# Projection weights, pages and the conv half's output weights moved into the attention pool, with earlier output-projection staging and a new filler schedule

A Trainium2 kernel in Tile, reviewed for correctness before it was run.

## The reference

~~~python
import jax, jax.numpy as jnp
from jax import lax
import numpy as np
D_MODEL = 1024
BATCH = 1
SEQ = 1024
DEPTH = 1
N_META = 16
D_MIX = D_MODEL
HEAD_DIM = 64
D_ATTN = D_MIX // 2
N_ATTN_HEADS = D_ATTN // HEAD_DIM
D_CONV = D_MIX - D_ATTN
N_CONV_GROUPS = D_CONV // HEAD_DIM
CONV_WIDTH = 3
D_FF = 4 * D_MODEL
Q_BLOCK = 128
EPS = 1e-5
NEG_INF = -1e30
D_IN_PROJ = 3 * D_ATTN + N_ATTN_HEADS + 3 * D_CONV
kernel_name = "hymba_fox_shortconv_block"
def rms_norm(x, g):
    xf = x.astype(jnp.float32)
    y = xf * lax.rsqrt(jnp.mean(xf * xf, axis=-1, keepdims=True) + EPS)
    return (y * g.astype(jnp.float32)).astype(x.dtype)
def head_rms_norm(y, n_groups, g):
    b, l, c = y.shape
    yf = y.astype(jnp.float32).reshape(b, l, n_groups, c // n_groups)
    yf = yf * lax.rsqrt(jnp.mean(yf * yf, axis=-1, keepdims=True) + EPS)
    return (yf.reshape(b, l, c) * g.astype(jnp.float32)).astype(y.dtype)
def forgetting_attention(q, k, v, log_f):
    L = q.shape[1]
    cum = jnp.cumsum(log_f.astype(jnp.float32), axis=1).transpose(0, 2, 1)
    scale = HEAD_DIM ** -0.5
    n_blocks = (L - N_META) // Q_BLOCK
    bounds = [(0, N_META)] + [(N_META + i * Q_BLOCK, N_META + (i + 1) * Q_BLOCK)
                              for i in range(n_blocks)]
    outs = []
    for lo, hi in bounds:
        qb, kb, vb = q[:, lo:hi], k[:, :hi], v[:, :hi]
        s = jnp.einsum('bqhd,bkhd->bhqk', qb, kb,
                       preferred_element_type=jnp.float32) * scale
        decay = cum[:, :, lo:hi, None] - cum[:, :, None, :hi]
        causal = jnp.arange(hi)[None, :] <= jnp.arange(lo, hi)[:, None]
        s = jnp.where(causal, s + decay, NEG_INF)
        p = jax.nn.softmax(s, axis=-1)
        outs.append(jnp.einsum('bhqk,bkhd->bqhd', p.astype(vb.dtype), vb))
    return jnp.concatenate(outs, axis=1)
def causal_depthwise_conv(u, w):
    L = u.shape[1]
    up = jnp.pad(u, ((0, 0), (CONV_WIDTH - 1, 0), (0, 0)))
    y = w[0] * up[:, 0:L]
    for kk in range(1, CONV_WIDTH):
        y = y + w[kk] * up[:, kk:kk + L]
    return y
def setup_inputs(seed: int = 0) -> dict:
    key = jax.random.key(seed)
    ks = jax.random.split(key, 14)
    f32 = jnp.float32
    x = jax.random.normal(ks[0], (BATCH, SEQ, D_MODEL), f32)
    meta_tokens = jax.random.normal(ks[1], (N_META, D_MODEL), f32)
    norm_mix_g = 1.0 + 0.02 * jax.random.normal(ks[2], (DEPTH, D_MODEL), f32)
    w_in = jax.random.normal(ks[3], (DEPTH, D_MODEL, D_IN_PROJ), f32) * D_MODEL ** -0.5
    b_f = (jnp.linspace(1.0, 6.0, N_ATTN_HEADS, dtype=f32)[None, :]
           + 0.1 * jax.random.normal(ks[4], (DEPTH, N_ATTN_HEADS), f32))
    conv_w = jax.random.normal(ks[5], (DEPTH, CONV_WIDTH, D_CONV), f32) * CONV_WIDTH ** -0.5
    out_norm_g = 1.0 + 0.02 * jax.random.normal(ks[6], (DEPTH, D_MIX), f32)
    w_out = jax.random.normal(ks[7], (DEPTH, D_MIX, D_MODEL), f32) * D_MIX ** -0.5
    norm_mlp_g = 1.0 + 0.02 * jax.random.normal(ks[8], (DEPTH, D_MODEL), f32)
    w_ff1 = jax.random.normal(ks[9], (DEPTH, D_MODEL, D_FF), f32) * D_MODEL ** -0.5
    w_ff2 = jax.random.normal(ks[10], (DEPTH, D_FF, D_MODEL), f32) * D_FF ** -0.5
    final_norm_g = 1.0 + 0.02 * jax.random.normal(ks[11], (D_MODEL,), f32)
    return {"x": x, "meta_tokens": meta_tokens, "norm_mix_g": norm_mix_g, "w_in": w_in,
            "b_f": b_f, "conv_w": conv_w, "out_norm_g": out_norm_g, "w_out": w_out,
            "norm_mlp_g": norm_mlp_g, "w_ff1": w_ff1, "w_ff2": w_ff2,
            "final_norm_g": final_norm_g}
def reference(x, meta_tokens, norm_mix_g, w_in, b_f, conv_w, out_norm_g, w_out,
              norm_mlp_g, w_ff1, w_ff2, final_norm_g):
    B = x.shape[0]
    meta = jnp.broadcast_to(meta_tokens.astype(x.dtype)[None], (B, N_META, D_MODEL))
    h = jnp.concatenate([meta, x], axis=1)
    L = h.shape[1]
    split_at = [D_ATTN, 2 * D_ATTN, 3 * D_ATTN, 3 * D_ATTN + N_ATTN_HEADS,
                3 * D_ATTN + N_ATTN_HEADS + D_CONV, 3 * D_ATTN + N_ATTN_HEADS + 2 * D_CONV]
    for layer in range(DEPTH):
        xn = rms_norm(h, norm_mix_g[layer])
        proj = jnp.einsum('bld,de->ble', xn, w_in[layer])
        q, k, v, f_logit, b_gate, c_gate, u = jnp.split(proj, split_at, axis=-1)
        log_f = jax.nn.log_sigmoid(f_logit.astype(jnp.float32) + b_f[layer].astype(jnp.float32))
        hs = (B, L, N_ATTN_HEADS, HEAD_DIM)
        y_attn = forgetting_attention(q.reshape(hs), k.reshape(hs), v.reshape(hs), log_f)
        y_attn = y_attn.reshape(B, L, D_ATTN)
        y_conv = b_gate * causal_depthwise_conv(c_gate * u, conv_w[layer].astype(u.dtype))
        y = jnp.concatenate([head_rms_norm(y_attn, N_ATTN_HEADS, out_norm_g[layer, :D_ATTN]),
                             head_rms_norm(y_conv, N_CONV_GROUPS, out_norm_g[layer, D_ATTN:])],
                            axis=-1)
        h = h + jnp.einsum('ble,ed->bld', y, w_out[layer])
        hn = rms_norm(h, norm_mlp_g[layer])
        a = jnp.square(jax.nn.relu(jnp.einsum('bld,df->blf', hn, w_ff1[layer])))
        h = h + jnp.einsum('blf,fd->bld', a, w_ff2[layer])
    h = rms_norm(h, final_norm_g)
    return h[:, N_META:]
_drawn_inputs = setup_inputs
def setup_inputs(seed=0):
    import zlib
    import numpy as np
    out = dict(_drawn_inputs(seed))
    spreads = {}
    factors = {'out_norm_g': 3.647, 'norm_mlp_g': 3.935, 'final_norm_g': 2.827}
    for name, (base, spread) in spreads.items():
        noise = np.random.default_rng([zlib.crc32(name.encode()), seed]).standard_normal(out[name].shape)
        drawn = base * np.exp(spread * noise) if base else spread * noise
        out[name] = __import__('jax').numpy.asarray(drawn.astype(out[name].dtype))
    for name, factor in factors.items():
        out[name] = (out[name] * factor).astype(out[name].dtype)
    return out
~~~

## The kernel before

This version passed the check below.

Parts that the change does not touch are left out, as marked.

~~~python
from collections import deque
from contextlib import ExitStack
from functools import partial
from itertools import chain, cycle
import concourse.bass as bass
import concourse.tile as tile
from concourse import mybir
from concourse.masks import make_identity
from concourse._compat import with_exitstack
F32 = mybir.dt.float32
F32R = mybir.dt.float32r
BF16 = mybir.dt.bfloat16
AF = mybir.ActivationFunctionType
ALU = mybir.AluOpType
AX = mybir.AxisListType
PSUM = bass.MemoryType.PSUM
DRAM = bass.MemoryType.DRAM
P = 128
EPS = 1e-5
NEG = -1e30
BANKS = {"S": 1, "tr": 2, "mm": 2, "pv": 1}
START = 14.0
QUOTA0 = [3.14, 3.29, 4.03, 4.17, 4.31, 5.26, 5.0, 2.8]
QUOTA1 = [1.3, 2.0, 2.0, 1.7, 1.5, 1.9, 0.4, 2.0]
SHARE = 0.8
BACKLOG = 1
SKIP = 4
LN_EXP_SET = 6
POOL_WV = (4, 6)
def r32(ap):
    return ap.bitcast(F32)
@with_exitstack
def hymba_block(
    ctx: ExitStack,
    tc: tile.TileContext,
    x, meta_tokens, norm_mix_g, w_in, b_f, conv_w, out_norm_g, w_out,
    norm_mlp_g, w_ff1, w_ff2, final_norm_g, out,
):
    nc = tc.nc
    T, D = x.shape[1], x.shape[2]
    NM = meta_tokens.shape[0]
    L = T + NM
    NT = T // P
    KD = D // P
    NH = b_f.shape[1]
    HD = 64
    DA = NH * HD
    DC = conv_w.shape[2]
    NP = NH // 2
    NC = DC // P
    FF = w_ff1.shape[2]
    NF = FF // P
    CV, CF, CB = 2 * DA, 3 * DA, 3 * DA + NH
    CC, CU = CB + DC, CB + 2 * DC
    NK = NT + 1
    LAST = L - NT * P
    SCALE = HD ** -0.5
    KPAD = 4
    TAIL = 32 + NM
    xf, wi = x[0], w_in[0]
    wo, w1, w2 = w_out[0], w_ff1[0], w_ff2[0]
    nc.scalar.add_instruction(mybir.InstLoadActFuncSet(
        name=nc.get_next_instruction_name(), act_func_set_id=LN_EXP_SET, ins=[], outs=[]))
    const = ctx.enter_context(tc.tile_pool(name="const", bufs=1))
    small = ctx.enter_context(tc.tile_pool(name="small", bufs=4))
    scr = ctx.enter_context(tc.tile_pool(name="scr", bufs=1, space=DRAM))
    ident = const.tile([P, P], F32, name="ident")
    make_identity(nc, ident)
    identb = const.tile([P, P], BF16, name="identb")
    nc.vector.tensor_copy(identb, ident)
    maskb = const.tile([P, P + KPAD], BF16, name="maskb")
    nc.gpsimd.memset(maskb, 0.0)
    nc.gpsimd.affine_select(
        out=maskb, in_=maskb, compare_op=ALU.is_ge, fill=NEG, base=0,
        pattern=[[-1, P + KPAD]], channel_multiplier=1,
    )
    bones = const.tile([P, P], F32R, name="bones")
# ... lines 78 to 80 left out
    epsc = const.tile([P, 1], F32, name="epsc")
    nc.vector.memset(epsc, EPS)
    onec = const.tile([P, 1], F32, name="onec")
    nc.vector.memset(onec, 1.0)
    og = const.tile([P, KD], F32, name="og")
    cw = const.tile([P, 3, NC], F32, name="cw")
    bfb = const.tile([P, NH], F32, name="bfb")
    ORDERED = [False]
    def pe(ins):
        return tc.keep_in_program_order(ins) if ORDERED[0] else ins
    FIRST = [True]
    def pin(ins):
        return tc.keep_in_program_order(ins) if FIRST[0] else ins
    def low(hi, lo, src, eng=None):
        pin((eng or nc.vector).tensor_tensor(out=lo, in0=src, in1=r32(hi), op=ALU.subtract))
    def split(hi, lo, src, eng=None):
        pin(nc.scalar.copy(hi, src))
        low(hi, lo, src, eng)
# ... lines 99 to 101 left out
    def rstd(ss, n, rows=P):
        v = small.tile([P, 1], F32, name="rs_v")[:rows]
        r = small.tile([P, 1], F32, name="rs_r")[:rows]
        t = small.tile([P, 1], F32, name="rs_t")[:rows]
# ... lines 106 to 110 left out
    def gain(pool, src, tag):
        g = pool.tile([P, D], F32, name=tag, bufs=1)
        pin(nc.sync.dma_start(g, src.broadcast_to([P, D])))
        return g
    q_scr = scr.tile([NP, 2, P, T], F32, name="q_scr")
    k_scr = scr.tile([NP, 2, P, L], F32, name="k_scr")
    v_scr = scr.tile([L, NH, 2, HD], F32, name="v_scr")
    qrow = scr.tile([NH, 4, T], F32, name="qrow")
    krow = scr.tile([NH, 4, L], F32, name="krow")
    y_att = [scr.tile([NP - 1, P, 512], F32, name=f"y_att{c}") for c in range(2)]
    y_conv = [scr.tile([NC, P, 512], F32, name=f"y_conv{c}") for c in range(2)]
    h_scr, r_scr = ([scr.tile([P, NT // 2, D], F32, name=f"{n}_scr{i}") for i in range(2)] for n in "hr")
    a_scr = [scr.tile([7, 2, P, T // 2], F32, name=f"a_scr{q}") for q in range(NF // 4)]
    proj = ExitStack()
    rp = proj.enter_context(tc.tile_pool(name="rp", bufs=1, reuse_waits="tile"))
    psum1 = ExitStack()
    pp = psum1.enter_context(tc.tile_pool(name="pp", bufs=2, space=PSUM, reuse_waits="tile"))
    xh = rp.tile([P, KD, L], F32R, name="xh")
    xl = rp.tile([P, KD, L], F32R, name="xl")
    def bank(tag):
        return pp.tile([P, 512], F32, name=tag, tag=tag, bufs=BANKS[tag])
    early = ExitStack()
    ep = early.enter_context(tc.tile_pool(name="ep", bufs=1, side="right", reuse_waits="tile"))
    NV = DA + NH
    wvh = ep.tile([P, KD, NV], F32R, name="wvh")
    wvl = ep.tile([P, KD, NV], F32R, name="wvl")
    tokens = [(xf[t * P:(t + 1) * P], P, NM + t * P) for t in range(NT)] + [(meta_tokens, NM, 0)]
    xts = []
    def load_tokens():
        src, rows, col = tokens[len(xts)]
        xt = ep.tile([P, D], F32, name="xt", bufs=3)[:rows]
# ... lines 142 to 146 left out
    def load_wv():
        k = len(wvr)
        wvr.append(ep.tile([P, NV], F32, name="wvr", bufs=KD))
# ... lines 150 to 158 left out
    crow = ep.tile([NH, 2, L], F32, name="crow")
# ... lines 160 to 166 left out
    zt = ep.tile([P, NK, NH], F32, name="zt")
    nc.vector.memset(zt, 0.0)
    def norm(n):
        xt, rows, col = xts[n]
        xn = ep.tile([P, D], F32, name="xn", bufs=2)[:rows]
        ss = small.tile([P, 1], F32, name="ss")[:rows]
# ... lines 173 to 179 left out
    def turn(n, xn):
        _, rows, col = xts[n]
        for g in range(2):
# ... lines 183 to 187 left out
            split(xh[:, 4 * g:4 * g + 4, col:col + rows], xl[:, 4 * g:4 * g + 4, col:col + rows], psv)
    def mm3(ps, wh, wl, mh, ml, n):
        for k in range(n):
            pe(nc.tensor.matmul(ps, wh(k), mh(k), start=(k == 0), stop=False))
            pe(nc.tensor.matmul(ps, wh(k), ml(k), start=False, stop=False))
            pe(nc.tensor.matmul(ps, wl(k), mh(k), start=False, stop=(k == n - 1)))
    def value_tile(n):
        _, rows, c0 = xts[n]
        both = pp.tile([P, 3, 512], F32, name="S", bufs=BANKS["S"]) if n % 2 else None
        cut = ((0, 256), (256, NV - 256))
        cols, terms = rows, ((xh, wvh), (xh, wvl), (xl, wvh))
        if rows < P:
            cols = TAIL
            xm = ep.tile([P, KD, TAIL], F32R, name="xm")
# ... lines 202 to 212 left out
        vt = ep.tile([P, NH, 2, HD], F32R, name="vt", bufs=2)[:rows]
        for half in range(2):
            hs = slice(half * NH // 2, (half + 1) * NH // 2)
            v = ps[half]
            if rows < P:
                v = ep.tile([rows, NV - 256], F32, name="vm")[:, :cut[half][1]]
# ... lines 219 to 221 left out
            if half:
                nc.vector.tensor_tensor(out=zt[:rows, n], in0=v[:, 256:], in1=bfb[:rows], op=ALU.add)
        nc.sync.dma_start(v_scr[c0:c0 + rows], r32(vt))
    def split_wv(*ks):
        for k in ks:
            split(wvh[:, k], wvl[:, k], wvr[k], nc.gpsimd if k in POOL_WV else None)
    xn = norm(0)
    split_wv(0, 1)
    turn(0, xn)
    split_wv(2)
    xn = norm(1)
    split_wv(*range(3, KD))
    FIRST[0] = False
    for n in range(NK):
# ... lines 236 to 238 left out
        if n + 2 < NK:
            xn = norm(n + 2)
            if n + 3 < NK:
                load_tokens()
    lf = rp.tile([P, NK, NH], F32, name="lf")
# ... lines 244 to 246 left out
    nc.vector.scalar_tensor_tensor(out=lf, in0=zt, scalar=0.0, in1=lf, op0=ALU.min, op1=ALU.subtract)
    early.close()
    ap = ExitStack()
    at = ap.enter_context(tc.tile_pool(name="at", bufs=1, side="right", reuse_waits="tile"))
    def row():
        return at.tile([P, L], F32, name="pr", bufs=3)[:NH]
# ... lines 253 to 265 left out
    chi, clo = row(), row()
    split(chi.bitcast(F32R), clo.bitcast(F32R), cum)
    for j, c in enumerate((chi, clo)):
        nc.sync.dma_start(krow[:, j], c)
        nc.sync.dma_start(qrow[:, 2 + j], c[:, NM:])
    def load_cols(c0):
        wh = rp.tile([P, KD, P], F32R, name="wh", bufs=2)
        wl = rp.tile([P, KD, P], F32R, name="wl", bufs=2)
        for g in range(2):
            ks = slice(g * (KD // 2), (g + 1) * (KD // 2))
            raw = rp.tile([P, KD // 2, P], F32, name="wr", bufs=2)
            nc.sync.dma_start(raw, wi[ks.start * P:ks.stop * P, c0:c0 + P].rearrange("(k p) c -> p k c", p=P))
            split(wh[:, ks], wl[:, ks], raw, nc.gpsimd)
        return wh, wl
    def chunks(lo, n, parts):
        step = -(-n // parts)
        step += step % 2
        return [(lo + i, min(step, n - i)) for i in range(0, n, step)]
    pages = ExitStack()
    pt = pages.enter_context(tc.tile_pool(name="pt", bufs=1, reuse_waits="tile"))
    turns = cycle((pt, rp))
    def page(st):
        if "pool" not in st:
            st["pool"] = next(turns)
        return st["pool"].tile([P, L], F32, name="pg", bufs=2)
    pending = deque()
    y3 = {}
    def head_norm(src, kt, c, e2=None):
        st = {}
        s = src[:, c * 512:(c + 1) * 512]
        def squares():
            sq = st["sq"] = at.tile([P, 512], F32, name="n_sq", bufs=1)
            nc.scalar.activation(sq, s, AF.Square)
            st["sh"] = at.tile([P, 512], F32R, name="n_sh", bufs=1)
            st["sl"] = at.tile([P, 512], F32R, name="n_sl", bufs=1)
            split(st["sh"], st["sl"], sq, nc.gpsimd)
        def scaled():
            ps = bank("mm")
            pe(nc.tensor.matmul(ps, bones, st["sh"], start=True, stop=False))
            pe(nc.tensor.matmul(ps, bones, st["sl"], start=False, stop=e2 is None))
            for t in range(4 if e2 is not None else 0):
                w = e2[:, t].rearrange("p a b -> p (a b)")
                pe(nc.tensor.matmul(ps[:, t * P:(t + 1) * P], w, ident, start=False, stop=t == 3))
            r = st["sq"]
            nc.scalar.activation(r, ps, AF.Ln, bias=epsc if e2 is None else 0.0, scale=1.0 / HD)
            nc.scalar.activation(r, r, AF.Exp, scale=-0.5)
            y = at.tile([P, 512], F32, name="n_y", bufs=1)
            nc.vector.scalar_tensor_tensor(
                out=y, in0=s, scalar=og[:, kt:kt + 1], in1=r, op0=ALU.mult, op1=ALU.mult)
            if kt < NP - 1:
                nc.sync.dma_start(y_att[c][kt], y)
            elif kt < NP:
                split(y3["h"][:, c * 512:(c + 1) * 512], y3["l"][:, c * 512:(c + 1) * 512], y)
            else:
                nc.sync.dma_start(y_conv[c][kt - NP], y)
        return [squares, scaled]
    def q_group(p):
        st = {}
        def evac(ps, t0, n):
            if not st:
                st["h"], st["l"] = page(st), page(st)
            o = slice(t0 - NM, t0 - NM + n)
            hi = st["h"][:, o].bitcast(F32R)
            nc.scalar.mul(hi, ps, SCALE)
            nc.vector.scalar_tensor_tensor(
                out=st["l"][:, o].bitcast(F32R), in0=ps, scalar=SCALE, in1=r32(hi), op0=ALU.mult, op1=ALU.subtract)
        def done():
            nc.sync.dma_start(q_scr[p, 0], st["h"][:, :T])
            nc.sync.dma_start(q_scr[p, 1], st["l"][:, :T])
        return p * P, chunks(NM, T, 2), evac, done
    def k_group(p):
        st = {}
        def evac(ps, t0, n):
            if not st:
                st["h"], st["l"] = page(st), page(st)
            o = slice(t0, t0 + n)
            split(st["h"][:, o].bitcast(F32R), st["l"][:, o].bitcast(F32R), ps)
        def done():
            nc.sync.dma_start(k_scr[p, 0], st["h"])
            nc.sync.dma_start(k_scr[p, 1], st["l"])
        return DA + p * P, chunks(0, L, 3), evac, done
    def conv_groups(ct):
        st = {}
        p0 = NM - 2
        ch = chunks(p0, T + 2, 3)
        def evac_c(ps, t0, n):
            if not st:
                st["cu"] = page(st)
            nc.scalar.copy(st["cu"][:, t0 - p0:t0 - p0 + n], ps)
        def evac_u(ps, t0, n):
            cu = st["cu"][:, t0 - p0:t0 - p0 + n]
            nc.vector.tensor_tensor(out=cu, in0=ps, in1=cu, op=ALU.mult)
        def taps():
            cu = st["cu"]
            st["y"] = yc = page(st)[:, :T]
            nc.vector.tensor_scalar(yc, cu[:, 0:T], cw[:, 0, ct:ct + 1], None, op0=ALU.mult)
            for j in (1, 2):
                nc.vector.scalar_tensor_tensor(
                    out=yc, in0=cu[:, j:j + T], scalar=cw[:, j, ct:ct + 1], in1=yc, op0=ALU.mult, op1=ALU.add)
        def evac_b(ps, t0, n):
            s = st["y"][:, t0 - NM:t0 - NM + n]
            nc.vector.tensor_tensor(out=s, in0=ps, in1=s, op=ALU.mult)
        def norm():
            (a, b), (c, d) = head_norm(st["y"], NP + ct, 0), head_norm(st["y"], NP + ct, 1)
            def middle():
                b()
                c()
            pending.extend([a, middle, d])
        return [(CC + ct * P, ch, evac_c, None), (CU + ct * P, ch, evac_u, taps),
                (CB + ct * P, chunks(NM, T, 2), evac_b, norm)]
    def project(groups):
        w = load_cols(groups[0][0]) if groups else None
        for g, (_, ch, evac, done) in enumerate(groups):
            wh, wl = w
            for i, (t0, n) in enumerate(ch):
                ts = slice(t0, t0 + n)
                ps = bank("mm")[:, :n]
                if i == 0 and g + 1 < len(groups):
                    w = load_cols(groups[g + 1][0])
                for k in range(KD):
                    for a, (x_, y_) in enumerate(((wh, xh), (wh, xl), (wl, xh))):
                        pe(nc.tensor.matmul(ps, x_[:, k], y_[:, k, ts], start=k == 0 and a == 0,
                                            stop=k == KD - 1 and a == 2))
                        yield n / 2400
                evac(ps, t0, n)
            if done:
                done()
    def values(p):
        vhl = at.tile([P, NT, 2, 2, HD], F32R, name="vhl", bufs=2)
        src = v_scr[:NT * P, 2 * p:2 * p + 2].rearrange("t a b c -> t (a b c)")
        nc.sync.dma_start(r32(vhl).rearrange("p k a b c -> p k (a b c)"), src.rearrange("(a b) c -> b a c", b=P))
        return vhl
    def tail_values(h):
        vt = at.tile([TAIL, NT // 2, 2, HD], F32R, name="vtail", bufs=2)
        nc.gpsimd.memset(r32(vt), 0.0)
        src = v_scr[2 * P:, h].rearrange("t b c -> t (b c)")
        for r in (0, TAIL - NM):
            dst = r32(vt[r:r + NM]).rearrange("p q b c -> p q (b c)")
            n = NT // 2 - 1
            rows = src[:n * 2 * P].rearrange("(a b) c -> b a c", b=2 * P)
            nc.sync.dma_start(dst[:, :n], rows[:NM])
            nc.sync.dma_start(dst[:, n], src[n * 2 * P:])
        return vt
    def stacks(h):
        p, j = divmod(h, 2)
        js = slice(j * HD, (j + 1) * HD)
        ka = at.tile([P, L + KPAD], F32R, name="ka", bufs=2)
        kb = at.tile([P, L + KPAD], F32R, name="kb", bufs=2)
        qa = at.tile([P, T], F32R, name="qa", bufs=2)
        qb = at.tile([P, T], F32R, name="qb", bufs=2)
        for dst, src in ((qa[:HD], q_scr[p, 0, js]), (ka[:HD, :L], k_scr[p, 0, js]),
                         (qa[HD:], q_scr[p, 1, js]), (ka[HD:, :L], k_scr[p, 0, js]),
                         (qb[:HD], q_scr[p, 0, js]), (kb[:HD, :L], k_scr[p, 1, js]),
                         (qb[HD:HD + 4], qrow[h]), (kb[HD:HD + 4, :L], krow[h])):
            nc.sync.dma_start(r32(dst), src)
        nc.gpsimd.memset(r32(ka[:, L:]), 0.0)
        nc.gpsimd.memset(r32(kb[:HD + 4, L:]), 0.0)
        return qa, qb, ka, kb
    GT = 4
    tails = [const.tile([TAIL, 2 * P], F32R, name=f"tail{i}") for i in range(2)]
    for t in tails:
        nc.vector.memset(r32(t), 0.0)
    def scores(i, st, s):
# ... lines 429 to 436 left out
        ps = pp.tile([P, 3, 512], F32, name="S", bufs=BANKS["S"])
        for c in range(nch):
# ... lines 439 to 441 left out
            pe(nc.tensor.matmul(ps[:, c, :w], qb[:HD + 4, qs], kb[:HD + 4, ks], start=False, stop=not last))
            if last:
                pe(nc.tensor.matmul(ps[:, c, v - P - pad:v], identb, maskb[:, :P + pad], start=False, stop=True))
        ps = ps[:, :nch, :v]
        nm = small.tile([P, 1], F32, name="nm")
        nc.vector.tensor_reduce(nm, ps, axis=AX.XY, op=ALU.max, negate=True)
        pr = at.tile([P, L + KPAD], F32, name="pr", bufs=3)
        if n < nb * P:
            nc.gpsimd.memset(pr[:, n:nb * P], 0.0)
        nc.scalar.activation(
            pr[:, :n + pad].rearrange("p (a b) -> p a b", b=v), ps, AF.Exp, bias=nm, accum_out=s)
        return pr
    def transposed(i, pr, ph, pl):
        nb = 2 * (i // 2) + 2
        e = i % 2
        es = slice(e * P, (e + 1) * P)
        for g in range(len(ph)):
            a = min(GT, nb - g * GT)
            ps = bank("tr").rearrange("p (a b) -> p a b", b=P)[:, :a]
            for jj in range(a):
                kt = g * GT + jj
                pe(nc.tensor.transpose(ps[:, jj], pr[:, kt * P:(kt + 1) * P], ident))
            split(ph[g][:, :a, es], pl[g][:, :a, es], ps)
    def transposed_tail(i, pr, tail):
        ps = bank("tr")[:NM, :P]
        pe(nc.tensor.transpose(ps, pr[:, (i + 1) * P:(i + 1) * P + NM], ident))
        split(tail[:NM, P:], tail[TAIL - NM:, P:], ps)
    def weighted(j, qb, vhl, vt, ph, pl, tail, o):
        nb = 2 * qb + 2
        ps = bank("pv")[:, :2 * P]
        for kt in range(nb):
            g, jj = divmod(kt, GT)
            v = vhl[:, kt, j].rearrange("p a b -> p (a b)")
            pe(nc.tensor.matmul(ps, v, ph[g][:, jj], start=(kt == 0), stop=False))
            pe(nc.tensor.matmul(ps, v, pl[g][:, jj], start=False, stop=False))
        pe(nc.tensor.matmul(ps, vt[:, qb].rearrange("p a b -> p (a b)"), tail, start=False, stop=True))
        mine, other = slice(j * HD, (j + 1) * HD), slice((1 - j) * HD, (2 - j) * HD)
        ob = o[mine, qb * 2 * P:(qb + 1) * 2 * P]
        nc.scalar.copy(ob, ps[other])
        nc.vector.tensor_tensor(out=ob, in0=ps[mine], in1=ob, op=ALU.add)
    def attention_norm(p, c):
        ts = slice(4 * c, 4 * c + 4)
        se = at.tile([P, 4, 2], F32, name="se", bufs=1)
        nc.vector.tensor_scalar(se, sums[p][:, ts], HD * EPS, None, op0=ALU.mult)
        e2 = at.tile([P, 4, 2, HD], F32, name="e2", bufs=1)
        both = [t.unsqueeze(3).broadcast_to([P, 4, 2, HD]) for t in (se, sums[p][:, ts])]
        nc.gpsimd.tensor_tensor(out=e2, in0=both[0], in1=both[1], op=ALU.mult)
        pending.extend(head_norm(o[p], p, c, e2))
    after = {}
    opool, wcpool, ahead = ExitStack(), ExitStack(), ExitStack()
    def load_wo(k, wh, wl):
        for c in range(2):
            cs = slice(c * 512, (c + 1) * 512)
            raw = after["op"].tile([P, 512], F32, name="raw", bufs=2)
            pe(nc.sync.dma_start(raw, wo[k * P:(k + 1) * P, cs]))
            split(wh[:, cs], wl[:, cs], raw)
        return wh, wl
    def y_rows(src, t):
        c, r = divmod(t * P, 512)
        return src[c][:, :, r:r + P].rearrange("k p c -> p k c")
    def split_y(raw, n, eng=nc.gpsimd):
        yh = after["op"].tile([P, 4, P], F32R, name="yh", bufs=2)
        yl = after["op"].tile([P, 4, P], F32R, name="yl", bufs=2)
        split(yh[:, :n], yl[:, :n], raw, eng)
        return yh, yl
    def load_y(src, t, n):
        raw = after["op"].tile([P, 512], F32, name="raw", bufs=2).rearrange("p (k c) -> p k c", c=P)[:, :n]
        pe(nc.sync.dma_start(raw, y_rows(src, t)))
        return split_y(raw, n)
    def wo_ahead():
        pages.close()
        tw = ahead.enter_context(tc.tile_pool(name="tw", bufs=1, side="right", reuse_waits="tile"))
        raws = after["raws"] = [tw.tile([P, D], F32, name=f"ahead{k}") for k in range(NC - 1)]
        y = after["y0"] = tw.tile([P, NC, P], F32, name="y0")
        nc.sync.dma_start(y, y_rows(y_conv, 0))
        for k in range(NC - 1):
            nc.sync.dma_start(raws[k], wo[(NP + k) * P:(NP + k + 1) * P])
    def out_begin():
        while pending:
            pending.popleft()()
        proj.close()
        op = after["op"] = opool.enter_context(tc.tile_pool(name="op", bufs=1, reuse_waits="tile"))
        y3["h"] = op.tile([P, T], F32R, name="y3h")
        y3["l"] = op.tile([P, T], F32R, name="y3l")
        after["wa"] = [[op.tile([P, D], F32R, name=f"wa{i}{k}") for i in range(2)] for k in range(NP)]
        wc = wcpool.enter_context(tc.tile_pool(name="wc", bufs=1, reuse_waits="tile"))
        w = [[wc.tile([P, D], F32R, name=f"wc{i}{k}") for i in range(2)] for k in range(NC)]
        y = split_y(after["y0"], NC)
        for k in range(NC - 1):
            split(*w[k], after["raws"][k])
        load_wo(NP + NC - 1, *w[NC - 1])
        after["wc"], after["y"] = w, y
    def row_tile():
        return after["op"].tile([P, D], F32, name="h2", bufs=3)
    def h_rows(t):
        return h_scr[t // 4][:, t % 4]
    def out_conv():
        w, y = (after[n] for n in ("wc", "y"))
        for _ in range(SKIP):
            yield 1.8
        kept = None
        for t in range(NT):
            ts = slice(t * P, (t + 1) * P)
            row = row_tile()
            pe(nc.sync.dma_start(row, xf[ts]))
            yh, yl = y
            for c in range(2):
                cs = slice(c * 512, (c + 1) * 512)
                ps = bank("mm")
                for k in range(NC):
                    for a, (y_, w_) in enumerate(((yh, w[k][0]), (yh, w[k][1]), (yl, w[k][0]))):
                        pe(nc.tensor.matmul(ps, y_[:, k], w_[:, cs], start=k == 0 and a == 0,
                                            stop=k == NC - 1 and a == 2))
                        yield 512 / 2400
                if t == c == 0:
                    ahead.close()
                if c == 0 and t == NT - 1:
                    raw = after["raw1"] = after["op"].tile([P, NP - 1, P], F32, name="raw1")
                    pe(nc.sync.dma_start(raw, y_rows(y_att, NT // 2)))
                elif c == 0:
                    y = load_y(y_conv, t + 1, NC)
                elif c and t == NT - 2:
                    after["y"] = [load_y(y_att, 0, NP - 1)]
                elif c and 0 < t <= NP:
                    load_wo(t - 1, *after["wa"][t - 1])
                nc.vector.tensor_tensor(out=row[:, cs], in0=ps, in1=row[:, cs], op=ALU.add)
            if kept:
                nc.sync.dma_start(*kept)
            kept = h_rows(t), row
        after["kept"] = kept
    for _ in project([q_group(0), k_group(0)]):
        pass
    c = [conv_groups(ct) for ct in range(NC)]
    q_last, k_last = q_group(NP - 1), k_group(NP - 1)
    def q_done():
        q_last[3]()
        wo_ahead()
    def k_done():
        k_last[3]()
        out_begin()
    groups = [q_group(1), k_group(1), *c[0], *c[1], q_group(2), k_group(2), *c[2], *c[3],
              (*q_last[:3], q_done), (*k_last[:3], k_done)]
    filler = chain(project(groups), out_conv())
    def fill(us):
        while us > 0:
            us -= next(filler, us)
    slots = [(h, i) for h in range(NH) for i in range(NT)]
    st, vhl, vt = {0: stacks(0)}, {0: values(0)}, {0: tail_values(0)}
    o = {p: at.tile([P, T], F32, name="opair", bufs=2) for p in range(1)}
    sums = {p: at.tile([P, NT, 2], F32, name="sums", bufs=2) for p in range(1)}
    ORDERED[0] = True
    fill(START)
    pr = scores(0, st[0], sums[0][:, 0, 0:1])
    late = None
    for t, (h, i) in enumerate(slots):
        p, j = divmod(h, 2)
        if i % 2 == 0:
            ng = -(-(i + 2) // GT)
            ph = [at.tile([P, GT, 2 * P], F32R, name="pth", bufs=3) for _ in range(ng)]
            pl = [at.tile([P, GT, 2 * P], F32R, name="ptl", bufs=3) for _ in range(ng)]
# ... lines 602 to 604 left out
        if t + 1 < len(slots):
            h1, i1 = slots[t + 1]
            p1, j1 = divmod(h1, 2)
            if p1 not in o:
                o[p1] = at.tile([P, T], F32, name="opair", bufs=2)
                sums[p1] = at.tile([P, NT, 2], F32, name="sums", bufs=2)
            pr = scores(i1, st[h1], sums[p1][:, i1, j1:j1 + 1])
        quota = (QUOTA1 if "op" in after else QUOTA0)[i]
        fill(quota * SHARE)
        if late:
            late()
            late = None
        if i % 2:
            transposed_tail(i, done_pr, tail)
            late = partial(weighted, j, i // 2, vhl[p], vt[h], ph, pl, tail, o[p])
            if i % 4 == 3 and j:
                def late(f=late, p=p, c=i // 4):
                    f()
                    attention_norm(p, c)
        if pending and (i % 2 == 0 or len(pending) > BACKLOG):
            pending.popleft()()
        if i == 5 and h + 1 < NH:
            st[h + 1] = stacks(h + 1)
            vt[h + 1] = tail_values(h + 1)
            if j:
                vhl[p + 1] = values(p + 1)
        fill(quota * (1 - SHARE))
    late()
    while pending:
        fill(4.0)
        pending.popleft()()
    for _ in filler:
        pass
    ap.close()
    psum1.close()
    HT, HK, HD2 = T // 2, KD // 2, D // 2
    NPAIR = NF // 2
    FIRST[0] = True
    wcpool.close()
    xs, tmp, fw_, pw_ = (ExitStack() for _ in range(4))
    bx = xs.enter_context(tc.tile_pool(name="bx", bufs=1, side="right", reuse_waits="tile"))
    os = tmp.enter_context(tc.tile_pool(name="os", bufs=1, side="right", reuse_waits="tile"))
    pw = pw_.enter_context(tc.tile_pool(name="pw", bufs=3, space=PSUM, reuse_waits="tile"))
    pa = pw_.enter_context(tc.tile_pool(name="pa", bufs=2, space=PSUM, reuse_waits="tile"))
    def wide():
        return pw.tile([P, D], F32, name="wide", tag="wide", bufs=3)
    def pair(pool, shape, tag, bufs=1):
        return [pool.tile(shape, F32R, name=f"{tag}{i}", bufs=bufs) for i in "hl"]
# ... lines 653 to 656 left out
    def dma(out, src):
        return pin(nc.sync.dma_start(out, src))
    def add(out, a, b, eng=nc.vector):
        pin(eng.tensor_tensor(out=out, in0=a, in1=b, op=ALU.add))
# ... lines 661 to 664 left out
    def copy(out, src):
        pin(nc.scalar.copy(out, src))
    xa, xb, xc = (pair(bx, [P, KD, HT], n) for n in ("xa", "xb", "xc"))
    xd = pair(bx, [P, HK, HT], "xd")
    tform = {"b11": half(xa, 0), "b21": half(xa, 1), "t1": half(xb, 0), "t4": half(xb, 1),
             "t2": half(xc, 0), "t3": half(xc, 1), "b22": xd}
    TOK = [0, 4, 1, 5, 2, 3, 6, 7]
    rows, ys_, yraw = {}, {0: after["y"][0]}, {1: after["raw1"]}
    def fetch_y(i):
        if i < NT:
            raw = after["op"].tile([P, 512], F32, name="raw", bufs=2)[:, :(NP - 1) * P]
            yraw[i] = raw.rearrange("p (k c) -> p k c", c=P)
            dma(yraw[i], y_rows(y_att, TOK[i]))
    def split_rows(i):
        if i < NT:
            ys_[TOK[i]] = split_y(yraw.pop(i), NP - 1, nc.vector)
    def fetch_row(i):
        if i < NT:
            t = TOK[i]
            rows[t] = row_tile()
# ... lines 685 to 692 left out
    def rest_of(row, g, dst, gap=()):
        ss = small.tile([P, 1], F32, name="ss")
        act(dst, row, AF.Square, accum_out=ss)
        v = small.tile([P, 1], F32, name="rs_v")
        r = small.tile([P, 1], F32, name="rs_r")
        t = small.tile([P, 1], F32, name="rs_t")
# ... lines 699 to 718 left out
    def row_done(i, gap=()):
        row = rows[TOK[i]]
        add(row, pss.pop(i), row)
        hn[i] = os.tile([P, D], F32, name="hn", bufs=2)
# ... lines 723 to 732 left out
    def first_hi(i):
        j, ts = token_cols(i)
        copy(xa[0][:, :, ts], turned[i])
        xr[j] = os.tile([P, KD, P], F32, name="xr", bufs=2)
# ... lines 737 to 740 left out
    def other(j):
        if j not in xt:
            xt[j] = os.tile([P, KD, P], F32, name="xt", bufs=1)
# ... lines 744 to 766 left out
    AHEAD = 3
    fw = fw_.enter_context(tc.tile_pool(name="fw", bufs=1, side="right", reuse_waits="tile"))
    tops, top_raw = [], deque()
    def top_load():
        n, j = divmod(len(tops) + len(top_raw), 2)
        if n < AHEAD:
            top_raw.append(fw.tile([P, HK, P], F32, name="w1t", bufs=2))
# ... lines 774 to 811 left out
    wr1 = mlp.enter_context(tc.tile_pool(name="wr1", bufs=1, reuse_waits="tile"))
    wf1 = mlp.enter_context(tc.tile_pool(name="wf1", bufs=1, reuse_waits="tile"))
    cvp = mlp.enter_context(tc.tile_pool(name="cvp", bufs=1, reuse_waits="tile"))
    apools, form = [], {}
    def acc(n=1):
        return [p2.tile([P, 512], F32, name="acc", tag="acc", bufs=8) for _ in range(n)]
    def product(w, m, ps=None):
        if ps is None:
            ps, = acc()
# ... lines 821 to 824 left out
    class Hidden:
        def __init__(self, n):
            self.n, self.made = n, n < AHEAD
            self.cv = cvp.tile([P, 2, HT], F32, name="cv", bufs=3)
        def blocks(self):
            pool = apools[(self.n + 1) % len(apools)]
            self.ac = pool.tile([P, 4, HT], F32, name="ac", bufs=1)
            self.sm = pool.tile([P, 3, HT], F32, name="sm", bufs=1)
        def p1(self, w, ps=None):
            copy(self.cv[:, 0], product(w, tform["b11"], ps))
        def p2(self, w, ps=None):
            self.b2 = product(w, tform["b21"], ps)
        def block0(self, out):
# ... lines 838 to 872 left out
    def w1_load(n):
        form["raw"] = wr1.tile([P, KD, 2, P], F32, name="w1r", bufs=1)
        dma(form["raw"].rearrange("p k a c -> p k (a c)"),
            w1[:, 2 * n * P:2 * (n + 1) * P].rearrange("(k p) c -> p k c", p=P))
    def w1_sums(eng=nc.gpsimd, which=range(4)):
        a11, a12, a21, a22 = (form["raw"][:, j * HK:(j + 1) * HK, i] for i in range(2) for j in range(2))
        if 0 in which:
            form["sums"] = wr1.tile([P, 4, HK, P], F32, name="w1s", bufs=1)
# ... lines 881 to 897 left out
    def ahead_1(n):
        bank = pa.tile([P, 512], F32, name="ahead", tag="ahead", bufs=2)
        hid[n].ps = product(tops[2 * n], tform["b11"], bank)
    def ahead_2(n):
        bank = pa.tile([P, 512], F32, name="ahead", tag="ahead", bufs=2)
# ... lines 903 to 949 left out
    p2 = ctx.enter_context(tc.tile_pool(name="p2", bufs=8, space=PSUM, reuse_waits="tile"))
    turn_a22.append(mlp.enter_context(tc.tile_pool(name="wa2", bufs=1, reuse_waits="tile")))
    apools.append(mlp.enter_context(tc.tile_pool(name="ac1", bufs=1, reuse_waits="tile")))
    apools.append(xs.enter_context(tc.tile_pool(name="ac2", bufs=1, side="right", reuse_waits="tile")))
    A_FORM = {1: 0, 7: 1, 2: 2, 4: 3, 5: 4, 6: 5, 3: 6}
    ORDER = (1, 2, 3, 5, 6, 7, 4)
    NQ = NPAIR // 2
# ... lines 957 to 963 left out
    def load_ahead(i):
        raw = wr1.tile([P, KD, 2, P], F32, name="w1r", bufs=1).rearrange("p (a k) c d -> p a k (c d)", a=4)
# ... lines 966 to 977 left out
    def load(i, pool, n_ar, n_w):
        p, q = steps[i]
        raw = pool.tile([P, 2, HT], F32, name="ar", bufs=n_ar)
        dma(raw, a_scr[q][A_FORM[p]].rearrange("i p c -> p i c"))
        w = None
        if p in (2, 4):
            w = pool.tile([P, 2, HD2], F32, name="w2r", bufs=n_w)
# ... lines 985 to 992 left out
        loaded[i] = raw, w
    def cast(i, pool, bufs):
        p, q = steps[i]
        raw, m = loaded.pop(i)
# ... lines 997 to 1014 left out
    for n in range(NPAIR):
# ... lines 1016 to 1020 left out
        if n == NPAIR - 1:
            s1 = s1_.enter_context(tc.tile_pool(name="s1", bufs=1, side="right", reuse_waits="tile"))
# ... lines 1023 to 1078 left out
        h.squares(2)
    def second(banks, forms, first, last, tts=range(NH2)):
        for tt in tts:
            for f, (w, m) in enumerate(forms):
# ... lines 1083 to 1091 left out
    right = [ctx.enter_context(tc.tile_pool(name=n, bufs=1, side="right", reuse_waits="tile")) for n in ("sr", "r11", "sp")]
    raws, r11, sp = right
    res["11"] = {q: r11.tile([P, 2, HD2], F32, name=f"w11_{q}") for q in [*range(2, NQ), 0, 1]}
# ... lines 1095 to 1101 left out
    op2 = ctx.enter_context(tc.tile_pool(name="op2", bufs=1, reuse_waits="tile"))
    vp = ctx.enter_context(tc.tile_pool(name="vp", bufs=1, reuse_waits="tile"))
    r2 = rpool.enter_context(tc.tile_pool(name="r2", bufs=1, reuse_waits="tile"))
    for n in ("22", "12"):
        res[n] = [r2.tile([P, 2, HD2], F32, name=f"w{n}_{q}") for q in range(NQ)]
    ht = [[op2.tile([P, D], F32, name=f"ht{i}{tt}") for tt in range(NH2)] for i in range(2)]
    v = [vp.tile([P, HD2], F32, name=f"v{tt}") for tt in range(NH2)]
# ... lines 1109 to 1112 left out
    def first_rows(tt):
        o = op2.tile([P, D], F32, name="orow", bufs=2)
# ... lines 1115 to 1121 left out
    def last_rows(tt):
        ss, row = sst[tt], ht[1][tt]
        o = ht[0][tt]
        s2 = small.tile([P, 1], F32, name="ss")
        w = small.tile([P, 1], F32, name="rs_v")
        r = small.tile([P, 1], F32, name="rs_r")
        t = small.tile([P, 1], F32, name="rs_t")
# ... lines 1129 to 1139 left out
    def done(p, b, tt):
# ... lines 1141 to 1152 left out
        elif p == 7:
# ... lines 1154 to 1156 left out
            ss = sst[tt] = op2.tile([P, 3], F32, name=f"ss{tt}")
            act(v[tt], h1[:, hi], AF.Square, accum_out=ss[:, 0:1])
    for i in range(2, len(steps)):
        p, q = steps[i]
        if i + 2 < len(steps):
            if steps[i + 2] == (4, NQ - TAIL2):
                rpool.close()
                tp = ctx.enter_context(tc.tile_pool(name="tp", bufs=1, reuse_waits="tile"))
# ... lines 1165 to 1208 left out
_INS = ['x', 'meta_tokens', 'norm_mix_g', 'w_in', 'b_f', 'conv_w', 'out_norm_g', 'w_out',
        'norm_mlp_g', 'w_ff1', 'w_ff2', 'final_norm_g']
_OUTS = [((1, 1024, 1024), 'float32')]
def kernel(**inputs):
# ... lines 1213 to 1219 left out
    for name in _INS:
        a = _np.ascontiguousarray(inputs[name])
        arrays[f"in_{name}_dram"] = a
        args.append(nc.dram_tensor(f"in_{name}_dram", a.shape, _mybir.dt.from_np(a.dtype), kind="ExternalInput").ap())
    for i, (shape, dtype) in enumerate(_OUTS):
        dt = _mybir.dt.from_np(_np.dtype(dtype))
        args.append(nc.dram_tensor(f"out_{i}_dram", shape, dt, kind="ExternalOutput").ap())
# ... lines 1227 to 1232 left out
~~~

## The change

The change overlaps the convolution half of the output projection more tightly with attention, and drops the `pt`, `tw` and `wc` pools and the idle `SKIP` yields. Projection weights and pages move into the `at` pool. The conv rows of `w_out` then go into slots already there: a `vhl` buffer, a page pair and the two `wh`/`wl` pairs. `out_first` starts these loads when the last projection group begins, and `out_begin` finishes them when that group ends. The group order puts q/k of each pair ahead of need, guarded by `ready`, and one `QUOTA` table paces the filler.

~~~diff
--- before.py
+++ after.py
@@ -19,13 +19,11 @@
 EPS = 1e-5
 NEG = -1e30
 BANKS = {"S": 1, "tr": 2, "mm": 2, "pv": 1}
 START = 14.0
-QUOTA0 = [3.14, 3.29, 4.03, 4.17, 4.31, 5.26, 5.0, 2.8]
-QUOTA1 = [1.3, 2.0, 2.0, 1.7, 1.5, 1.9, 0.4, 2.0]
+QUOTA = [2.6, 2.7, 3.2, 3.35, 3.4, 4.2, 4.0, 2.25]
 SHARE = 0.8
 BACKLOG = 1
-SKIP = 4
 LN_EXP_SET = 6
 POOL_WV = (4, 6)
 def r32(ap):
     return ap.bitcast(F32)
@@ -267,29 +265,31 @@
     split(chi.bitcast(F32R), clo.bitcast(F32R), cum)
     for j, c in enumerate((chi, clo)):
         nc.sync.dma_start(krow[:, j], c)
         nc.sync.dma_start(qrow[:, 2 + j], c[:, NM:])
+    def w_tiles():
+        return [at.tile([P, KD, P], F32R, name=n, bufs=2) for n in ("wh", "wl")]
     def load_cols(c0):
-        wh = rp.tile([P, KD, P], F32R, name="wh", bufs=2)
-        wl = rp.tile([P, KD, P], F32R, name="wl", bufs=2)
+        wh, wl = w_tiles()
         for g in range(2):
             ks = slice(g * (KD // 2), (g + 1) * (KD // 2))
-            raw = rp.tile([P, KD // 2, P], F32, name="wr", bufs=2)
+            raw = at.tile([P, KD // 2, P], F32, name="wr", bufs=2)
             nc.sync.dma_start(raw, wi[ks.start * P:ks.stop * P, c0:c0 + P].rearrange("(k p) c -> p k c", p=P))
             split(wh[:, ks], wl[:, ks], raw, nc.gpsimd)
         return wh, wl
     def chunks(lo, n, parts):
         step = -(-n // parts)
         step += step % 2
         return [(lo + i, min(step, n - i)) for i in range(0, n, step)]
-    pages = ExitStack()
-    pt = pages.enter_context(tc.tile_pool(name="pt", bufs=1, reuse_waits="tile"))
-    turns = cycle((pt, rp))
-    def page(st):
-        if "pool" not in st:
-            st["pool"] = next(turns)
-        return st["pool"].tile([P, L], F32, name="pg", bufs=2)
+    turns = cycle(("pga", "pgb"))
+    def page(st, dtype=F32):
+        if "tag" not in st:
+            st["tag"] = next(turns)
+        return at.tile([P, L], dtype, name=st["tag"], bufs=2)
     pending = deque()
+    def flush():
+        while pending:
+            pending.popleft()()
     y3 = {}
     def head_norm(src, kt, c, e2=None):
         st = {}
         s = src[:, c * 512:(c + 1) * 512]
@@ -364,20 +364,21 @@
                     out=yc, in0=cu[:, j:j + T], scalar=cw[:, j, ct:ct + 1], in1=yc, op0=ALU.mult, op1=ALU.add)
         def evac_b(ps, t0, n):
             s = st["y"][:, t0 - NM:t0 - NM + n]
             nc.vector.tensor_tensor(out=s, in0=ps, in1=s, op=ALU.mult)
-        def norm():
-            (a, b), (c, d) = head_norm(st["y"], NP + ct, 0), head_norm(st["y"], NP + ct, 1)
-            def middle():
-                b()
-                c()
-            pending.extend([a, middle, d])
+            steps = head_norm(st["y"], NP + ct, (t0 - NM) // 512)
+            if ct == NC - 1:
+                flush()
+                steps.pop(0)()
+            pending.extend(steps)
         return [(CC + ct * P, ch, evac_c, None), (CU + ct * P, ch, evac_u, taps),
-                (CB + ct * P, chunks(NM, T, 2), evac_b, norm)]
+                (CB + ct * P, chunks(NM, T, 2), evac_b, None)]
     def project(groups):
         w = load_cols(groups[0][0]) if groups else None
         for g, (_, ch, evac, done) in enumerate(groups):
             wh, wl = w
+            if g == len(groups) - 1:
+                out_first()
             for i, (t0, n) in enumerate(ch):
                 ts = slice(t0, t0 + n)
                 ps = bank("mm")[:, :n]
                 if i == 0 and g + 1 < len(groups):
@@ -487,9 +488,9 @@
         both = [t.unsqueeze(3).broadcast_to([P, 4, 2, HD]) for t in (se, sums[p][:, ts])]
         nc.gpsimd.tensor_tensor(out=e2, in0=both[0], in1=both[1], op=ALU.mult)
         pending.extend(head_norm(o[p], p, c, e2))
     after = {}
-    opool, wcpool, ahead = ExitStack(), ExitStack(), ExitStack()
+    opool = ExitStack()
     def load_wo(k, wh, wl):
         for c in range(2):
             cs = slice(c * 512, (c + 1) * 512)
             raw = after["op"].tile([P, 512], F32, name="raw", bufs=2)
@@ -507,39 +508,47 @@
     def load_y(src, t, n):
         raw = after["op"].tile([P, 512], F32, name="raw", bufs=2).rearrange("p (k c) -> p k c", c=P)[:, :n]
         pe(nc.sync.dma_start(raw, y_rows(src, t)))
         return split_y(raw, n)
-    def wo_ahead():
-        pages.close()
-        tw = ahead.enter_context(tc.tile_pool(name="tw", bufs=1, side="right", reuse_waits="tile"))
-        raws = after["raws"] = [tw.tile([P, D], F32, name=f"ahead{k}") for k in range(NC - 1)]
-        y = after["y0"] = tw.tile([P, NC, P], F32, name="y0")
-        nc.sync.dma_start(y, y_rows(y_conv, 0))
-        for k in range(NC - 1):
-            nc.sync.dma_start(raws[k], wo[(NP + k) * P:(NP + k + 1) * P])
+    def load_wc(k, w):
+        w = [x[:, :D] for x in w]
+        for c in range(2):
+            cs = slice(c * 512, (c + 1) * 512)
+            raw = at.tile([P, KD // 2, P], F32, name="wr", bufs=2).rearrange("p k c -> p (k c)")
+            nc.sync.dma_start(raw, wo[(NP + k) * P:(NP + k + 1) * P, cs])
+            split(w[0][:, cs], w[1][:, cs], raw, nc.gpsimd if k == 0 else None)
+        after["wc"].append(w)
+    def out_first():
+        after["wc"] = []
+        y = [at.tile([P, NC, P], F32R, name=f"y0{i}") for i in "hl"]
+        raw = at.tile([P, NC, P], F32, name="y0r")
+        after["y0"] = raw, y
+        nc.sync.dma_start(raw[:, :NC - 1], y_rows(y_conv, 0)[:, :NC - 1])
+        both = at.tile([P, NT, 2, 2, HD], F32R, name="vhl", bufs=2).rearrange("p k a b c -> p (k a b c)")
+        load_wc(0, [both[:, :D], both[:, D:]])
+        st = {}
+        load_wc(1, [page(st, F32R) for _ in range(2)])
+        load_wc(2, [x.rearrange("p k c -> p (k c)") for x in w_tiles()])
+        split(y[0][:, :NC - 1], y[1][:, :NC - 1], raw[:, :NC - 1], nc.gpsimd)
     def out_begin():
-        while pending:
+        proj.close()
+        while len(pending) > 1:
             pending.popleft()()
-        proj.close()
+        raw, y = after["y0"]
+        nc.sync.dma_start(raw[:, NC - 1:], y_rows(y_conv, 0)[:, NC - 1:])
+        load_wc(NC - 1, [x.rearrange("p k c -> p (k c)") for x in w_tiles()])
+        split(y[0][:, NC - 1:], y[1][:, NC - 1:], raw[:, NC - 1:])
+        after["y"] = y
         op = after["op"] = opool.enter_context(tc.tile_pool(name="op", bufs=1, reuse_waits="tile"))
         y3["h"] = op.tile([P, T], F32R, name="y3h")
         y3["l"] = op.tile([P, T], F32R, name="y3l")
         after["wa"] = [[op.tile([P, D], F32R, name=f"wa{i}{k}") for i in range(2)] for k in range(NP)]
-        wc = wcpool.enter_context(tc.tile_pool(name="wc", bufs=1, reuse_waits="tile"))
-        w = [[wc.tile([P, D], F32R, name=f"wc{i}{k}") for i in range(2)] for k in range(NC)]
-        y = split_y(after["y0"], NC)
-        for k in range(NC - 1):
-            split(*w[k], after["raws"][k])
-        load_wo(NP + NC - 1, *w[NC - 1])
-        after["wc"], after["y"] = w, y
     def row_tile():
         return after["op"].tile([P, D], F32, name="h2", bufs=3)
     def h_rows(t):
         return h_scr[t // 4][:, t % 4]
     def out_conv():
         w, y = (after[n] for n in ("wc", "y"))
-        for _ in range(SKIP):
-            yield 1.8
         kept = None
         for t in range(NT):
             ts = slice(t * P, (t + 1) * P)
             row = row_tile()
@@ -552,10 +561,10 @@
                     for a, (y_, w_) in enumerate(((yh, w[k][0]), (yh, w[k][1]), (yl, w[k][0]))):
                         pe(nc.tensor.matmul(ps, y_[:, k], w_[:, cs], start=k == 0 and a == 0,
                                             stop=k == NC - 1 and a == 2))
                         yield 512 / 2400
-                if t == c == 0:
-                    ahead.close()
+                if c == 0 and t == 3:
+                    flush()
                 if c == 0 and t == NT - 1:
                     raw = after["raw1"] = after["op"].tile([P, NP - 1, P], F32, name="raw1")
                     pe(nc.sync.dma_start(raw, y_rows(y_att, NT // 2)))
                 elif c == 0:
@@ -571,17 +580,17 @@
         after["kept"] = kept
     for _ in project([q_group(0), k_group(0)]):
         pass
     c = [conv_groups(ct) for ct in range(NC)]
-    q_last, k_last = q_group(NP - 1), k_group(NP - 1)
-    def q_done():
-        q_last[3]()
-        wo_ahead()
-    def k_done():
-        k_last[3]()
-        out_begin()
-    groups = [q_group(1), k_group(1), *c[0], *c[1], q_group(2), k_group(2), *c[2], *c[3],
-              (*q_last[:3], q_done), (*k_last[:3], k_done)]
+    ready = {0}
+    def qk(p):
+        q, k = q_group(p), k_group(p)
+        def done():
+            k[3]()
+            ready.add(p)
+        return q, (*k[:3], done)
+    last = c[NC - 1].pop()
+    groups = [*qk(1), *c[0], *c[1], *qk(2), *c[2], *qk(3), *c[3], (*last[:3], out_begin)]
     filler = chain(project(groups), out_conv())
     def fill(us):
         while us > 0:
             us -= next(filler, us)
@@ -608,9 +617,9 @@
             if p1 not in o:
                 o[p1] = at.tile([P, T], F32, name="opair", bufs=2)
                 sums[p1] = at.tile([P, NT, 2], F32, name="sums", bufs=2)
             pr = scores(i1, st[h1], sums[p1][:, i1, j1:j1 + 1])
-        quota = (QUOTA1 if "op" in after else QUOTA0)[i]
+        quota = QUOTA[i]
         fill(quota * SHARE)
         if late:
             late()
             late = None
@@ -623,8 +632,10 @@
                     attention_norm(p, c)
         if pending and (i % 2 == 0 or len(pending) > BACKLOG):
             pending.popleft()()
         if i == 5 and h + 1 < NH:
+            while (h + 1) // 2 not in ready:
+                next(filler)
             st[h + 1] = stacks(h + 1)
             vt[h + 1] = tail_values(h + 1)
             if j:
                 vhl[p + 1] = values(p + 1)
@@ -639,9 +650,8 @@
     psum1.close()
     HT, HK, HD2 = T // 2, KD // 2, D // 2
     NPAIR = NF // 2
     FIRST[0] = True
-    wcpool.close()
     xs, tmp, fw_, pw_ = (ExitStack() for _ in range(4))
     bx = xs.enter_context(tc.tile_pool(name="bx", bufs=1, side="right", reuse_waits="tile"))
     os = tmp.enter_context(tc.tile_pool(name="os", bufs=1, side="right", reuse_waits="tile"))
     pw = pw_.enter_context(tc.tile_pool(name="pw", bufs=3, space=PSUM, reuse_waits="tile"))
~~~

## The check

The check is the build for the chip, then a run in the instruction-level simulator with its race detector on. The run must end, and the outputs must be finite and agree with the reference within bounds. The ways it can end:

A. it passes
B. a data race: two accesses to the same memory (SBUF, PSUM or DRAM) that nothing orders, a PSUM bank conflict among them
C. a semaphore race: a wait that different increments can meet, or an increment or clear that is not ordered with a wait and can change what the wait sees
D. deadlock or hang: instructions wait on each other for ever, whether the build finds the cycle, the simulator stops, or the run times out
E. NaN or inf turns up in an output or on the way
F. wrong values: finite, but they differ from the reference by more than the check allows
G. a read of memory that was never written or still holds another tile's data, or an access out of bounds
H. the build refuses the kernel: no space, an operand or instruction that the hardware rules do not allow, or a check of the builder such as low-precision accumulation
I. the chip stops the program with an error

## The review, before the run

**SBUF space.** By my count `at` grows from about 109.4 KB to 152.6 KB per partition: `wh`/`wl` 16 KB, `wr` 4 KB, pages 16.6 KB, `y0*` 6 KB. `rp` shrinks to 66.8 KB and `op` is 67.1 KB. With const and small, the total while `at` and `op` are open is about 224.2 KB. The old version peaked near 228.0 KB (`op` + `wc` + `at` + `tw`) and built, so space is safe. PSUM use is still 3+2+2+1 banks.

**`wh`/`wl`, two slots.** Group g and its prefetched successor hold both. In the last group nothing is prefetched, so `load_wc(2, …w_tiles())` takes the slot of group g-1. `load_wc(NC - 1, …)` in `out_begin` takes the last group's slot after its matmuls. Safe.

**`vhl`, two slots.** Filler advances about 27 us per head after the 14 us start. The last group starts at about 174.7 us, near slot (5,7), and `out_conv` at about 185 us, near (6,2). The tile `both` must wait for `vhl[2]`, last read by the `weighted` call emitted at (6,0). No ordered matmul needs `both` before `out_conv`, so no cycle forms.

**Pages.** c2's output page is reused by k3, first evacuated at about 147 us, (4,7). Its norm steps should leave `pending` by (4,6). The margin is tight but positive.

**`ready`.** Pair 1 is done at 20.6 us, pair 2 at 102.8 and pair 3 at 154.2. They are needed at roughly 60, 115 and 169 us, so the forcing loop should never burst.

**Norm of the last conv tile.** `flush()` and `steps.pop(0)()` keep each squares step next to its `scaled`. When `out_begin` loads `y_rows(y_conv, 0)[:, NC - 1:]`, the chunk 0 result has been emitted. Chunk 1 is flushed at `c == 0 and t == 3`, before `load_y(y_conv, 4, NC)`. `y3` exists before the last pair's norm. All safe.

**The hook in `project`.** The least trusted place is

`if g == len(groups) - 1: out_first()`

`project` is called twice. The first call is unchanged: `for _ in project([q_group(0), k_group(0)]): pass`. There `len(groups) - 1` is 1, so `out_first` also runs when `k_group(0)` begins. That is before `filler` exists and before any conv group has been projected.

In this early run the first transfer is

`nc.sync.dma_start(raw[:, :NC - 1], y_rows(y_conv, 0)[:, :NC - 1])`

`y_conv[0]` is a DRAM scratch tile. Its only writer is `nc.sync.dma_start(y_conv[c][kt - NP], y)` in `head_norm`, for conv tiles. The first of those is queued only in `c[0]`'s last group, at about 46 us of filler. The early transfer therefore has no producer. Tile can only order the later writes after this read, as a WAR dependency; it cannot supply the data.

The transfer fetches three 128x128 blocks of never-written memory, NaN in the simulator. `split(y[0][:, :NC - 1], y[1][:, :NC - 1], raw[:, :NC - 1], nc.gpsimd)` then consumes them on ScalarE and GpSimd.

The rest of the early run is waste. It takes a `vhl` slot, a page pair and a `wh`/`wl` pair, and `after["wc"]` is rebuilt by the real call. The bad `y0` tiles are also replaced by the second `out_first`, so the final output would not carry the NaN. The illegal read still happens, and no line guards it.

How it surfaces is the remaining doubt. It may be reported as a read of unwritten memory or as NaN at the copy. The builder could also object. It passes only if neither build nor simulator looks at intermediate reads.

**Numerics.** The hi/lo splits and the three-term products are unchanged.

Chances: A 0.08, B 0.02, C 0.01, D 0.08, E 0.22, F 0.02, G 0.50, H 0.06, I 0.01.

Forecast: G

## The result

The version produced NaN or inf.

~~~text
NonfiniteError: y_conv0_94 has 49152 nan elements, 100%
~~~

## The repair

A later version passed the same check. Against the failing version:

~~~diff
--- before.py
+++ after.py
@@ -370,19 +370,19 @@
                 flush()
                 steps.pop(0)()
             pending.extend(steps)
         return [(CC + ct * P, ch, evac_c, None), (CU + ct * P, ch, evac_u, taps),
                 (CB + ct * P, chunks(NM, T, 2), evac_b, None)]
     def project(groups):
         w = load_cols(groups[0][0]) if groups else None
         for g, (_, ch, evac, done) in enumerate(groups):
             wh, wl = w
-            if g == len(groups) - 1:
+            if done is out_begin:
                 out_first()
             for i, (t0, n) in enumerate(ch):
                 ts = slice(t0, t0 + n)
                 ps = bank("mm")[:, :n]
                 if i == 0 and g + 1 < len(groups):
                     w = load_cols(groups[g + 1][0])
                 for k in range(KD):
                     for a, (x_, y_) in enumerate(((wh, xh), (wh, xl), (wl, xh))):
                         pe(nc.tensor.matmul(ps, x_[:, k], y_[:, k, ts], start=k == 0 and a == 0,
~~~

## Why

The fault is the test that decides when the conv half's staging starts:

`if g == len(groups) - 1:`
`out_first()`

`project` is called twice. The long call runs inside `filler = chain(project(groups), out_conv())`, and its last group is the one the change means. The short call comes first: `for _ in project([q_group(0), k_group(0)]):`. Its list has two entries, so `len(groups) - 1` is 1 and the test is true when `k_group(0)` starts. `out_first` then runs before any conv group has been projected.

In that early run it issues

`nc.sync.dma_start(raw[:, :NC - 1], y_rows(y_conv, 0)[:, :NC - 1])`

`y_rows(y_conv, 0)` takes `divmod(0, 512)`, so it reads `y_conv[0]`, columns 0 to 127, as a P x NC x P block. The slice keeps NC - 1 = 3 of the four conv tiles: 128 x 3 x 128 = 49152 elements. That is exactly the count in `NonfiniteError: y_conv0_94 has 49152 nan elements, 100%`, and `y_conv0` is the name given to that scratch tile. The whole tile holds 4 x 128 x 512 = 262144 elements, so the count matches this read and not the tile.

The only shown writer of `y_conv[0]` is `nc.sync.dma_start(y_conv[c][kt - NP], y)` in `head_norm`. For conv tiles its steps are queued by `evac_b`, which belongs to groups in the second call. No write precedes the early read in code order, so Tile has no read-after-write dependency to enforce. The simulator fills unwritten memory with NaN, so all of the block is NaN. That explains the 100%.

The repair changes one line, to `if done is out_begin:`. In the first call the completion functions are the local `done` of `q_group` and of `k_group`, so the test is false. In the second call only the entry `(*last[:3], out_begin)` carries `out_begin`: the other conv entries carry `taps` or `None`, and the `qk` entries carry their own `done`. `out_first` therefore runs once, at the start of the last conv group. The chunk 0 norms of conv tiles 0, 1 and 2 have been queued long before by then.

This cures the cause. The read now has a producer and the tile dependency orders the two; no check is loosened. It also removes the early run's other effects: three needless `load_wc` calls, one `vhl` slot, one `wh`/`wl` pair and one extra step of `turns`. The diff contains nothing else.

The repaired version passed, so the pool moves, the group order, `QUOTA` and the `ready` guard met this check with that line. The failing run stopped on the NaN. It does not show whether the early call would have caused a second failure through its slots or the shifted page rotation. The message also does not name the instruction; the count and the tile name point to this transfer in `out_first`, and the pass after the one-line repair points to its early run.

## On a chip

By the code, probably no wrong output: the second `out_first` and `out_begin` allocate and fill the `y0` tiles and `after["wc"]` again before `out_conv` uses them, so bytes read early from scratch would be discarded and the cost is wasted transfers and slots. What unwritten DRAM scratch holds on a chip is covered by nothing shown, and neither version was run on one.

## The review in hindsight

The review named the cause: it quoted `if g == len(groups) - 1: out_first()`, counted the two calls of `project`, and traced the early transfer to a `y_conv[0]` without a producer. It chose G at 0.50, with E at 0.22, so the letter was wrong.

The step that cost the letter was "It may be reported as a read of unwritten memory or as NaN at the copy", left undecided. It could have been weighed toward E, although the wording of G also covers a read of never-written memory. The `y_conv` tiles are allocated once each from the `scr` pool with `bufs=1` under their own names. Here, the bytes of `y_conv[0]` that were simply never written appeared in the simulator as NaN, and the review itself wrote "NaN in the simulator". Its own observation that three 128x128 blocks are fetched gives 49152 elements, the number in the message.

The remark that the final output would not carry the NaN does not count against E, because that case also covers NaN on the way.

## What to carry to other kernels

When a hook is added to a shared generator and keyed on position, such as the last entry of a list, list every call site and evaluate the test for each. A short warm-up call satisfies "last" too; keying on the entry's own completion function, as the repair does, avoided it here. For every scratch read that moves earlier, find the writes of all the bytes it reads and check that they come before it in code order: Tile's tracking gives a read no dependency on a write that the code issues later as its producer. In this simulator, a first read of never-written scratch came out as NaN.
